# A change to a kernel

A Trainium2 kernel in Tile. Each change is traced through the code before it is run; then its result is given, and at the end why.

## The inputs

From the reference program:

~~~python
D_MODEL = 1024
BATCH = 1
SEQ = 1024
DEPTH = 1
N_Q_HEADS = 8
HEAD_DIM = 64
N_KV_GROUPS = 2
ATTN_WIDTH = N_Q_HEADS * HEAD_DIM
CMP_BLOCK = 32
CMP_STRIDE = 16
CMP_HIDDEN = 256
SEL_BLOCK = 64
SEL_TOPN = 16
WINDOW = 512
Q_BLOCK = 128
LRU_WIDTH = D_MODEL - ATTN_WIDTH
LRU_BLOCKS = 8
LRU_BLOCK_DIM = LRU_WIDTH // LRU_BLOCKS
CONV_WIDTH = 4
LRU_C = 8.0
IN_WIDTH = ATTN_WIDTH + 6 * N_KV_GROUPS * HEAD_DIM + 3 * N_Q_HEADS + 2 * LRU_WIDTH
D_FF = 2816
NORM_EPS = 1e-6
kernel_name = 'hymba_nsa_rglru_macaron_sandwich'
_drawn_inputs = setup_inputs
def setup_inputs(seed: int = 0) -> dict:
    key = jax.random.key(seed)
    keys = iter(jax.random.split(key, 40))
    def nrm(shape, scale):
        return jax.random.normal(next(keys), shape, jnp.float32) * scale
    def gain(n):
        return 1.0 + nrm((DEPTH, n), 0.02)
    D, L = D_MODEL, DEPTH
    u = jax.random.uniform(next(keys), (L, LRU_WIDTH), jnp.float32, minval=0.9, maxval=0.999)
    sig = u ** (1.0 / LRU_C)
    lru_lambda = jnp.log(sig) - jnp.log1p(-sig)
    return {
        'x': nrm((BATCH, SEQ, D), 1.0),
        'ffn1_pre_g': gain(D), 'ffn1_post_g': gain(D),
        'ffn1_w_gate': nrm((L, D, D_FF), D ** -0.5), 'ffn1_w_up': nrm((L, D, D_FF), D ** -0.5),
        'ffn1_w_down': nrm((L, D_FF, D), D_FF ** -0.5),
        'mix_pre_g': gain(D), 'mix_post_g': gain(D),
        'w_in': nrm((L, D, IN_WIDTH), D ** -0.5),
        'cmp_k_pe': nrm((L, CMP_BLOCK, HEAD_DIM), 0.1),
        'cmp_k_w1': nrm((L, CMP_BLOCK * HEAD_DIM, CMP_HIDDEN), (CMP_BLOCK * HEAD_DIM) ** -0.5),
        'cmp_k_w2': nrm((L, CMP_HIDDEN, HEAD_DIM), CMP_HIDDEN ** -0.5),
        'cmp_v_pe': nrm((L, CMP_BLOCK, HEAD_DIM), 0.1),
        'cmp_v_w1': nrm((L, CMP_BLOCK * HEAD_DIM, CMP_HIDDEN), (CMP_BLOCK * HEAD_DIM) ** -0.5),
        'cmp_v_w2': nrm((L, CMP_HIDDEN, HEAD_DIM), CMP_HIDDEN ** -0.5),
        'conv_w': nrm((L, CONV_WIDTH, LRU_WIDTH), CONV_WIDTH ** -0.5),
        'conv_b': nrm((L, LRU_WIDTH), 0.01),
        'lru_w_a': nrm((L, LRU_BLOCKS, LRU_BLOCK_DIM, LRU_BLOCK_DIM), LRU_BLOCK_DIM ** -0.5),
        'lru_b_a': nrm((L, LRU_WIDTH), 0.01),
        'lru_w_x': nrm((L, LRU_BLOCKS, LRU_BLOCK_DIM, LRU_BLOCK_DIM), LRU_BLOCK_DIM ** -0.5),
        'lru_b_x': nrm((L, LRU_WIDTH), 0.01),
        'lru_lambda': lru_lambda,
        'attn_out_g': gain(ATTN_WIDTH), 'lru_out_g': gain(LRU_WIDTH),
        'w_out': nrm((L, D, D), D ** -0.5),
        'ffn2_pre_g': gain(D), 'ffn2_post_g': gain(D),
        'ffn2_w_gate': nrm((L, D, D_FF), D ** -0.5), 'ffn2_w_up': nrm((L, D, D_FF), D ** -0.5),
        'ffn2_w_down': nrm((L, D_FF, D), D_FF ** -0.5),
    }
def setup_inputs(seed=0):
    import zlib
    import numpy as np
    out = dict(_drawn_inputs(seed))
    spreads = {}
    factors = {'ffn1_pre_g': 3.48,
     'ffn1_post_g': 5.428,
     'mix_pre_g': 3.009,
     'mix_post_g': 13.101,
     'cmp_k_pe': 8.0,
     'lru_b_a': 54.135,
     'lru_b_x': 41.422,
     'attn_out_g': 23.895,
     'lru_out_g': 25.622,
     'ffn2_pre_g': 19.656,
     'ffn2_post_g': 36.445,
     'cmp_v_pe': 5.31,
     'conv_b': 4.517}
    for name, (base, spread) in spreads.items():
        noise = np.random.default_rng([zlib.crc32(name.encode()), seed]).standard_normal(out[name].shape)
        drawn = base * np.exp(spread * noise) if base else spread * noise
        out[name] = __import__('jax').numpy.asarray(drawn.astype(out[name].dtype))
    for name, factor in factors.items():
        out[name] = (out[name] * factor).astype(out[name].dtype)
    return out
~~~

## The kernel

This version passes the check below.

~~~python
from contextlib import ExitStack
import concourse.bass as bass
import concourse.tile as tile
from concourse import mybir
from concourse._compat import with_exitstack
from concourse.masks import make_identity
F32 = mybir.dt.float32
F32R = mybir.dt.float32r
BF16 = mybir.dt.bfloat16
AF = mybir.ActivationFunctionType
OP = mybir.AluOpType
PSUM = bass.MemoryType.PSUM
DRAM = bass.MemoryType.DRAM
D = 1024
T = 1024
HT = 512
DFF = 2816
NH = 8
DH = 64
NC = 63
LRU = 512
EPS = 1e-6
NEG = -1.0e32
CAP = 1.0e28
NP = 11
WR, WH, WS = 4, 6, 3
EARLY = 2
PJ, SC, PT_, SB, PTB = 2, 3, 2, 4, 4
SKEW = 2
LAG = 2
GELU_C = 0.7978845608028654
COL = dict(q=0, kc=512, vc=640, ks=768, vs=896, kw=1024, vw=1152, gl=1280, xr=1304, xg=1816)
@with_exitstack
def layer(ctx: ExitStack, tc: tile.TileContext, I: dict, out: bass.AP):
    nc = tc.nc
    def pool(stack, name, **kw):
        kw.setdefault("reuse_waits", "tile")
        return stack.enter_context(tc.tile_pool(name=name, bufs=1, **kw))
    const = pool(ctx, "const")
    small = pool(ctx, "small")
    wp = pool(ctx, "wp")
    dram = pool(ctx, "dram", space=DRAM, reuse_waits="pool")
    tt = nc.vector.tensor_tensor
    idt = const.tile([128, 128], F32, name="idt")
    make_identity(nc, idt)
    mhalf = const.tile([128, 1], F32, name="mhalf")
    nc.vector.memset(mhalf, -0.5)
    ones = const.tile([128, 1], F32, name="ones")
    nc.vector.memset(ones, 1.0)
    banks = {}
    def psum(stack, name, *groups):
        banks.clear()
        for i, tags in enumerate(groups):
            pl = pool(stack, f"{name}{i}", space=PSUM)
            banks.update({tag: (pl, n) for tag, n in tags.items()})
    def ptile(tag):
        pl, n = banks[tag]
        return pl.tile([128, 512], F32, name=tag, bufs=n)
    def either(cycle=[]):
        names = [t for t in ("pa", "pb") if t in banks] or ["sc", "pt"]
        cycle.append(0)
        return ptile(names[len(cycle) % 2])
    plan = [("ffn1_pre_g", 8), ("mix_pre_g", 8), ("ffn2_pre_g", 8), ("attn_out_g", 4), ("lru_out_g", 4),
            ("conv_b", 4), ("lru_b_a", 4), ("lru_b_x", 4), ("lru_lambda", 4), ("conv_w", 16)]
    PCOL = {}
    par = const.tile([128, 64], F32, name="par")
    def load_params():
        rows = const.tile([64, 128], F32, name="rows")
        at = 0
        for name, n in plan:
            src = I[name][0]
            src = src.rearrange("w (k p) -> (w k) p", p=128) if name == "conv_w" else src.rearrange("(k p) -> k p", p=128)
            nc.gpsimd.dma_start(rows[at:at + n, :], src)
            PCOL[name] = at
            at += n
        pp = either()
        nc.tensor.transpose(pp[:, :64], rows, idt[:64, :64])
        nc.vector.tensor_copy(par, pp[:, :64])
    def pcol(name, k):
        return par[:, PCOL[name] + k:PCOL[name] + k + 1]
    def bcast_row(dst, vec, scale):
        nc.gpsimd.dma_start(dst, bass.AP(tensor=vec.tensor, offset=vec.offset, ap=[[0, 128], [1, D]]))
        if scale != 1.0:
            nc.vector.tensor_scalar(dst, dst, scale, None, op0=OP.mult)
    def stat(name, shape=(128, 1), bufs=8):
        return small.tile(list(shape), F32, name=name, bufs=bufs)
    def rsqrt_mean(ss, n):
        v = stat("v")
        nc.vector.tensor_scalar(v, ss, 1.0 / n, EPS, op0=OP.mult, op1=OP.add)
        r = stat("r")
        nc.gpsimd.tensor_tensor(r, v, mhalf, op=OP.pow)
        return r
    def rms_scale(src, pl):
        junk = pl.tile([128, D], BF16, name="junk")
        ss = stat("ss")
        nc.scalar.activation(junk, src, AF.Square, accum_out=ss)
        return rsqrt_mean(ss, D)
    def split(hi, lo, src, sc=None):
        if sc is None:
            nc.scalar.activation(hi, src, AF.Copy)
            tt(lo, src, hi.bitcast(F32), op=OP.subtract)
        else:
            nc.scalar.activation(hi, src, AF.Copy, scale=sc)
            nc.vector.scalar_tensor_tensor(lo, src, sc, hi.bitcast(F32), op0=OP.mult, op1=OP.subtract)
    def halves(src, n=512, eng=None):
        w = wp.tile([128, 2, 512], F32R, name="wh", bufs=WH)
        if eng is None:
            split(w[:, 0, :n], w[:, 1, :n], src)
        else:
            eng.tensor_copy(w[:, 0, :n], src)
            tt(w[:, 1, :n], src, w[:, 0, :n].bitcast(F32), op=OP.subtract)
        return w
    def raw():
        return wp.tile([128, 2, 512], F32, name="wr", bufs=WR)
    def mm3(p, a, b, start, stop):
        nc.tensor.matmul(p, a[0], b[0], start=start, stop=False)
        nc.tensor.matmul(p, a[0], b[1], start=False, stop=False)
        nc.tensor.matmul(p, a[1], b[0], start=False, stop=stop)
    def cols(w, k, n=128):
        return w[:, 0, k * n:(k + 1) * n], w[:, 1, k * n:(k + 1) * n]
    def transposed(rows, dt, tag=None):
        p = ptile(tag) if tag else either()
        for t in range(4):
            nc.tensor.transpose(p[:, t * 128:(t + 1) * 128], rows[t][:, dt * 128:(dt + 1) * 128], idt)
        return p
    def then(*gens):
        for g in gens:
            yield from g
    def residual(pl, h, f, g, src, dst, norm):
        for t in range(4):
            rs = slice(h * HT + t * 128, h * HT + (t + 1) * 128)
            x = pl.tile([128, D], F32, name="xres")
            nc.sync.dma_start(x, src[rs])
            r = rms_scale(f[t], pl)
            nc.vector.scalar_tensor_tensor(f[t], f[t], r, g, op0=OP.mult, op1=OP.mult)
            yield
            tt(f[t], f[t], x, op=OP.add)
            nc.sync.dma_start(dst[rs], f[t])
            if norm:
                r = rms_scale(f[t], pl)
                nc.vector.tensor_scalar(f[t], f[t], r, None, op0=OP.mult)
            yield
    def run(gen):
        for _ in gen:
            pass
    def merge(*gens):
        live = [[g, n, 0] for g, n in gens]
        while live:
            it = min(live, key=lambda v: (v[2] + 0.5) / v[1])
            it[2] += 1
            if it[2] > it[1] + 1 or next(it[0], live) is live:
                live.remove(it)
    def rows_of(pl, name):
        return [pl.tile([128, D], F32, name=f"{name}{t}") for t in range(4)]
    hid = dram.tile([2, NP, 2, 128, HT], F32, name="hid")
    spill = dram.tile([EARLY, 2, 2, 128, HT], F32, name="spill")
    turn = [0]
    class Ffn:
        def __init__(self, name, gname, wg, wu, wd, gpost, src, dst, norm):
            self.name, self.g = name, gname
            self.Wgu = [I[w][0].rearrange("(k p) f -> p k f", p=128) for w in (wg, wu)]
            self.Wd = I[wd][0].rearrange("(k p) d -> p k d", p=128)
            self.gpost, self.src, self.dst, self.norm = I[gpost][0], src, dst, norm
            self.XH, self.A, self.pair = {}, {}, {}
            self.sws, self.shid, self.sxc = ExitStack(), ExitStack(), ExitStack()
            self.ws = pool(self.sws, "ws" + name)
            self.xa, self.xf, self.xd, self.ap, self.at = (
                pool(self.shid, n + name) for n in ("xa", "xf", "xd", "ap", "at"))
        def hat(self, pl, i, k, a, b=None, op=None, eng=None):
            if b is not None:
                s = self.xf.tile([128, HT], F32, name="xs", bufs=2)
                eng.tensor_tensor(s, a, b, op=op)
                a = s
            x = self.XH[i, k] = pl.tile([128, 2, HT], F32R, name=f"xh{i}_{k}", tag=f"xh{i}_{k}")
            split(x[:, 0], x[:, 1], a)
        def part(self, rows, dt, h):
            p = transposed(rows, dt)
            if dt < 4:
                x = self.xf.tile([128, HT], F32, name=f"x{h}_{dt}")
            else:
                if h == 0:
                    self.pair[dt] = self.xd.tile([128, 2, HT], F32, name="xp", tag=f"xh6_{dt - 4}")
                x = self.pair[dt][:, h]
            nc.scalar.activation(x, p, AF.Copy, scale=pcol(self.g, dt))
            return x
        def build0(self, rows):
            A = self.A
            for k in range(4):
                for dt in (k, k + 4):
                    A[dt] = self.part(rows, dt, 0)
                self.hat(self.xa, 5, k, A[k], A[k + 4], OP.add, nc.vector)
                self.hat(self.xa, 3, k, A[k])
        def build1(self, rows, close):
            A, B = self.A, {}
            xb = pool(self.shid, "xb" + self.name)
            for k in range(4):
                B[k + 4] = self.part(rows, k + 4, 1)
                self.hat(xb, 1, k, A[k], B[k + 4], OP.add, nc.vector)
                yield
            for k in range(4):
                self.hat(xb, 7, k, A[k + 4], B[k + 4], OP.subtract, nc.gpsimd)
                B[k] = self.part(rows, k, 1)
                yield
            close()
            xc = pool(self.sxc, "xc" + self.name, side="right")
            for k in range(4):
                self.hat(xc, 4, k, B[k + 4])
                yield
            for k in range(4):
                self.hat(xc, 2, k, B[k], B[k + 4], OP.add, nc.vector)
                yield
            for k in range(4):
                self.hat(self.xd, 6, k, B[k], A[k], OP.subtract, nc.gpsimd)
                yield
        def wsum(self, a, b, op, every):
            s = self.ws.tile([128, 512], F32, name="ws", bufs=WS)
            turn[0] += 1
            (nc.vector if turn[0] % every == 0 else nc.gpsimd).tensor_tensor(s, a, b, op=op)
            return s
        def load(self, m, f, js=(0, 1)):
            r = {}
            for j in js:
                r[j] = raw()
                nc.sync.dma_start(r[j].rearrange("p a (k n) -> p (a k) n", k=4),
                                  self.Wgu[m][:, :, (f + j * NP) * 128:(f + j * NP + 1) * 128])
            return r
        def prod(self, i, a, b=None, op=None):
            w = halves(self.wsum(a, b, op, 5) if op else a)
            q = either()
            for k in range(4):
                mm3(q, cols(w, k), (self.XH[i, k][:, 0], self.XH[i, k][:, 1]), k == 0, k == 3)
            return q
        def keep(self, name):
            return self.ap.tile([128, HT], F32, name=name, bufs=2)
        def first(self, r):
            b12, b22 = r[1][:, 0], r[1][:, 1]
            a, b, d = self.keep("ca"), self.keep("cb"), self.keep("cd")
            nc.scalar.activation(a, self.prod(5, b22), AF.Copy)
            q = self.prod(3, b12, b22, OP.subtract)
            nc.scalar.activation(b, q, AF.Copy)
            tt(d, q, a, op=OP.add)
            return a, b, d
        def rest(self, r, a, b):
            b11, b21, b12, b22 = r[0][:, 0], r[0][:, 1], r[1][:, 0], r[1][:, 1]
            g = self.keep("cg")
            q = self.prod(1, b11, b22, OP.add)
            tt(g, q, a, op=OP.subtract)
            tt(b, q, b, op=OP.add)
            tt(g, self.prod(7, b21, b22, OP.add), g, op=OP.add)
            q = self.prod(4, b21, b11, OP.subtract)
            tt(g, q, g, op=OP.add)
            nc.scalar.activation(a, q, AF.Copy)
            yield 0, 0, g
            q = self.prod(2, b11)
            tt(a, q, a, op=OP.add)
            tt(b, b, q, op=OP.subtract)
            yield 1, 0, a
            tt(b, self.prod(6, b11, b12, OP.add), b, op=OP.add)
            yield 1, 1, b
        def silu(self, S, h, j, c):
            S[h, j] = self.at.tile([128, HT], F32, name=f"S{h}{j}")
            nc.scalar.activation(S[h, j], c, AF.Silu)
        def product(self, S, f, h, j, c):
            tt(S[h, j], S[h, j], c, op=OP.mult)
            nc.sync.dma_start(hid[h, f, j], S[h, j])
        def early(self):
            for f in range(EARLY):
                S = {}
                for m in range(2):
                    a, b, d = self.first(self.load(m, f, (1,)))
                    nc.sync.dma_start(spill[f, m, 0], a)
                    nc.sync.dma_start(spill[f, m, 1], b)
                    if m == 0:
                        self.silu(S, 0, 1, d)
                    else:
                        self.product(S, f, 0, 1, d)
                    yield
        def hidden(self):
            for f in range(NP):
                S = {}
                for m in range(2):
                    r = self.load(m, f)
                    if f < EARLY:
                        a, b = self.keep("ca"), self.keep("cb")
                        nc.sync.dma_start(a, spill[f, m, 0])
                        nc.sync.dma_start(b, spill[f, m, 1])
                        outs = []
                    else:
                        a, b, d = self.first(r)
                        outs = [(0, 1, d)]
                    for v in then(outs, self.rest(r, a, b)):
                        if m == 0:
                            self.silu(S, *v)
                        else:
                            self.product(S, f, *v)
        def down(self, under=None, beside=None):
            self.shid.close()
            self.sxc.close()
            sp, s1, s0, sh = (ExitStack() for _ in range(4))
            if under:
                under()
            rp = pool(sp, "rp" + self.name, side="right")
            f1 = {1: rows_of(pool(s1, "f1" + self.name, side="right"), "f1_")}
            f1[0] = rows_of(pool(s0, "f0" + self.name, side="right"), "f0_")
            hp = [pool(sh, "ha" + self.name), pool(sh, "hb" + self.name)]
            g = rp.tile([128, D], F32, name="gpost")
            bcast_row(g, self.gpost, 0.5)
            def res(h):
                return residual(rp, h, f1[h], g, self.src, self.dst, self.norm)
            self.products(hp, f1, lambda: run(res(0)), beside(f1[0]) if beside else ())
            sh.close()
            self.sws.close()
            return f1, res(1), sp, s1, s0
        def products(self, hp, f1, done, beside):
            Wd, T_ = self.Wd, {}
            def load(i, j, f):
                T_[i, j, f] = x = hp[(i, j) == (2, 2) or f > 7].tile([128, HT], F32, name=f"h{max(i, j)}{i * j}_{f}")
                nc.sync.dma_start(x, hid[i - 1, f, j - 1])
            XA = {1: ((1, 1), (2, 2), OP.add), 2: ((2, 1), (2, 2), OP.add), 3: ((1, 1),), 4: ((2, 2),),
                  5: ((1, 1), (1, 2), OP.add), 6: ((2, 1), (1, 1), OP.subtract), 7: ((1, 2), (2, 2), OP.subtract)}
            WB = {1: ((1, 1), (2, 2), OP.add), 2: ((1, 1),), 3: ((1, 2), (2, 2), OP.subtract),
                  4: ((2, 1), (1, 1), OP.subtract), 5: ((2, 2),), 6: ((1, 1), (1, 2), OP.add),
                  7: ((2, 1), (2, 2), OP.add)}
            AHEAD = {3: (2, 2), 4: (2, 1)}
            def prod(i, tag, side=()):
                X = [ptile(tag) for _ in range(4)]
                side = iter(side)
                for f in range(NP):
                    if i == 5:
                        load(1, 1, f)
                        load(1, 2, f)
                    v = XA[i]
                    t = [T_[*ij, f] for ij in v[:2]] if len(v) == 3 else T_[*v[0], f]
                    x = halves(self.wsum(*t, v[2], 4) if len(v) == 3 else t)
                    v, r = WB[i], raw()
                    if i in (6, 7):
                        nc.sync.dma_start(r, Wd[:, f + (i == 7) * NP].rearrange("p (j n) -> p j n", j=2))
                    else:
                        for n, (k, j) in enumerate(v[:2]):
                            nc.sync.dma_start(r[:, n], Wd[:, f + (k - 1) * NP, (j - 1) * 512:j * 512])
                    w = halves(self.wsum(r[:, 0], r[:, 1], v[2], 4) if len(v) == 3 else r[:, 0])
                    if i in AHEAD:
                        load(*AHEAD[i], f)
                    for t in range(4):
                        mm3(X[t], cols(x, t), (w[:, 0], w[:, 1]), f == 0, f == NP - 1)
                    next(side, None)
                for _ in side:
                    pass
                return X
            def L(h, t):
                return f1[h][t][:, 0:512]
            def R(h, t):
                return f1[h][t][:, 512:1024]
            for t, X in enumerate(prod(5, "pa")):
                nc.scalar.activation(L(0, t), X, AF.Copy)
            for t, X in enumerate(prod(3, "pb")):
                nc.scalar.activation(R(1, t), X, AF.Copy)
                tt(R(0, t), X, L(0, t), op=OP.add)
            for t, X in enumerate(prod(1, "pa")):
                tt(L(0, t), X, L(0, t), op=OP.subtract)
                tt(R(1, t), X, R(1, t), op=OP.add)
            for t, X in enumerate(prod(7, "pb")):
                tt(L(0, t), X, L(0, t), op=OP.add)
            for t, X in enumerate(prod(4, "pa")):
                tt(L(0, t), X, L(0, t), op=OP.add)
                nc.scalar.activation(L(1, t), X, AF.Copy)
            done()
            for t, X in enumerate(prod(2, "pb")):
                tt(L(1, t), X, L(1, t), op=OP.add)
                tt(R(1, t), R(1, t), X, op=OP.subtract)
            for t, X in enumerate(prod(6, "pa", beside)):
                tt(R(1, t), X, R(1, t), op=OP.add)
    X = I["x"][0]
    h1 = dram.tile([T, D], F32, name="h1")
    h2 = dram.tile([T, D], F32, name="h2")
    dq = [[dram.tile([128, 2, HT], F32, name=f"dq{h}{c}") for c in range(4)] for h in range(2)]
    dy = [[dram.tile([8, 128, 256], F32, name=f"dy{h}{pr}") for pr in range(2)] for h in range(2)]
    dl = [dram.tile([512, HT], F32, name=f"dl{h}") for h in range(2)]
    K2 = {which: dram.tile([128, T], F32, name="d" + which) for which in ("kc", "vc")}
    fps, sr1, sr0 = (ExitStack() for _ in range(3))
    psum(fps, "psf", dict(pa=4), dict(pb=4))
    F1 = Ffn("1", "ffn1_pre_g", "ffn1_w_gate", "ffn1_w_up", "ffn1_w_down", "ffn1_post_g", X, h1, True)
    r1p = pool(sr1, "r1", side="right")
    r0p = pool(sr0, "r0", side="right")
    def load_norm(pl, h):
        rows = rows_of(pl, "x")
        for t in range(4):
            nc.sync.dma_start(rows[t], X[h * HT + t * 128:h * HT + (t + 1) * 128])
        for t in range(4):
            r = rms_scale(rows[t], r1p)
            nc.vector.tensor_scalar(rows[t], rows[t], r, None, op0=OP.mult)
        return rows
    rows0 = load_norm(r0p, 0)
    load_params()
    F1.build0(rows0)
    rows1 = load_norm(r1p, 1)
    sr0.close()
    merge((F1.build1(rows1, sr1.close), 20), (F1.early(), 2 * EARLY))
    F1.hidden()
    def to_T(pl, rows, res, tag):
        for dt in range(8):
            p = transposed(rows, dt, tag)
            x = pl.tile([128, 2, HT], F32R, name=f"xT{dt}")
            split(x[:, 0], x[:, 1], p, pcol("mix_pre_g", dt))
            res.append(x)
            yield
    sxta, eps_ = ExitStack(), ExitStack()
    xT = [[], []]
    f1, res1, srp, sf1, sf0 = F1.down(lambda: xT.append(pool(sxta, "xta", side="right")),
                                      lambda rows: to_T(xT[2], rows, xT[0], "pb"))
    sf0.close()
    fps.close()
    psum(eps_, "pse", dict(sc=SC, av=1), dict(pj=PJ, pt=PT_))
    skv, sxtb, sep, slk, slp, scp = (ExitStack() for _ in range(6))
    kv = pool(skv, "kv")
    KA = kv.tile([128, 2, 2, T], F32R, name="KA")
    V = kv.tile([128, 8, 2, 2, 128], F32R, name="V")
    KC = kv.tile([128, 2, 64], F32R, name="KC")
    VC = kv.tile([64, 2, 128], F32R, name="VC")
    gates = kv.tile([128, 8, 24], F32, name="gates")
    DS = kv.tile([128, 1024], F32, name="DS")
    DW = kv.tile([128, 640], F32, name="DW")
    DC = kv.tile([128, 128], F32, name="DC")
    qsc = kv.tile([128, 4], F32, name="qsc")
    def tables():
        nc.vector.memset(KC.bitcast(F32)[:, :, 63:64], 0.0)
        nc.vector.memset(VC.bitcast(F32), 0.0)
        for h in range(NH):
            nc.vector.memset(qsc[(h % 2) * 64:(h % 2) * 64 + 64, h // 2:h // 2 + 1], 2.0 ** (h - 2))
        for tl, n, step, base in ((DS, 1024, 1, -896), (DW, 640, 1, -512), (DC, 128, 16, -865)):
            nc.gpsimd.iota(tl, pattern=[[step, n]], base=base, channel_multiplier=-1,
                           allow_small_or_imprecise_dtypes=True)
            nc.gpsimd.affine_select(tl, tl, pattern=[[-step, n]], compare_op=OP.is_ge, fill=NEG, base=-base,
                                    channel_multiplier=1)
        nc.gpsimd.affine_select(DW, DW, pattern=[[1, 640]], compare_op=OP.is_ge, fill=NEG, base=511 - 512,
                                channel_multiplier=-1)
    Win = I["w_in"][0].rearrange("(k p) f -> p k f", p=128)
    def pipeline(tasks):
        def prep(c):
            if c is None:
                return None
            c0, n = c
            r = raw()
            if n < 128:
                nc.sync.dma_start(r[:, 0, :8 * n].rearrange("p (k n) -> p k n", k=8), Win[:, :, c0:c0 + n])
                return halves(r[:, 0, :8 * n], 8 * n, nc.gpsimd)
            nc.sync.dma_start(r.rearrange("p a (k n) -> p (a k) n", k=4), Win[:, :, c0:c0 + n])
            return [halves(r[:, a], 512, nc.gpsimd) for a in range(2)]
        nxt = prep(tasks[0][0])
        for i, (_, steps) in enumerate(tasks):
            w = nxt
            if i + 1 < len(tasks):
                nxt = prep(tasks[i + 1][0])
            yield from steps(w)
    def at(name, c=0, n=128):
        return COL[name] + c * 128, n
    def chain(p, w, h):
        for dt in range(8):
            mm3(p, cols(w[dt // 4], dt % 4), (xT[h][dt][:, 0], xT[h][dt][:, 1]), dt == 0, dt == 7)
            yield
    def in_cmp(h, which):
        def steps(w):
            p = ptile("pj")
            yield from chain(p, w, h)
            c = ep.tile([128, HT], F32, name="cv")
            nc.scalar.activation(c, p, AF.Copy)
            nc.sync.dma_start(K2[which][:, h * HT:(h + 1) * HT], c)
        return at(which), steps
    def in_key(h, br):
        def steps(w):
            p = ptile("pj")
            yield from chain(p, w, h)
            tl = ep.tile([128, 2, HT], F32R, name="tl", bufs=2)
            split(tl[:, 0], tl[:, 1], p)
            for g in range(2):
                for j in range(2):
                    nc.sync.dma_start(KA.bitcast(F32)[j * 64:(j + 1) * 64, g, br, h * HT:(h + 1) * HT],
                                      tl.bitcast(F32)[g * 64:(g + 1) * 64, j, :])
        return at(("ks", "kw")[br]), steps
    def in_query(h, c):
        def steps(w):
            p = ptile("pj")
            yield from chain(p, w, h)
            tl = ep.tile([128, 2, HT], F32R, name="tl", bufs=2)
            split(tl[:, 0], tl[:, 1], p, qsc[:, c:c + 1])
            nc.sync.dma_start(dq[h][c], tl.bitcast(F32))
        return at("q", c), steps
    def in_val(h, b):
        def steps(w):
            p = ptile("pj")
            yield from chain(p, w, h)
            c = ep.tile([128, HT], F32, name="cv")
            nc.scalar.activation(c, p, AF.Copy)
            yield
            yield
            pt = ptile("pt")
            for t in range(4):
                nc.tensor.transpose(pt[:, t * 128:(t + 1) * 128], c[:, t * 128:(t + 1) * 128], idt)
            pv = pt.rearrange("p (t g d) -> p t g d", t=4, g=2)
            split(V[:, h * 4:h * 4 + 4, b, :, 0:64], V[:, h * 4:h * 4 + 4, b, :, 64:128], pv)
        return at(("vs", "vw")[b]), steps
    def in_gate(h):
        def steps(w):
            p = ptile("pj")
            for dt in range(8):
                mm3(p[:24], cols(w, dt, 24), (xT[h][dt][:, 0], xT[h][dt][:, 1]), dt == 0, dt == 7)
                yield
            c = ep.tile([128, HT], F32, name="cv")
            nc.scalar.activation(c[:24], p[:24], AF.Exp, scale=-1.0)
            yield
            yield
            pt = ptile("pt")
            for t in range(4):
                nc.tensor.transpose(pt[:, t * 24:(t + 1) * 24], c[:24, t * 128:(t + 1) * 128], idt[:24, :24])
            g = gates[:, h * 4:h * 4 + 4].rearrange("p t n -> p (t n)")
            nc.vector.tensor_scalar(g, pt[:, :96], 1.0, None, op0=OP.add)
            nc.vector.reciprocal(g, g)
        return at("gl", 0, 24), steps
    lk = pool(slk, "lk")
    hx = lk.tile([128, 4, 3], F32, name="hx")
    hst = lk.tile([128, 4], F32, name="hst")
    lc = lk.tile([128, 8, 4], F32, name="lc")
    ab, ey, s_, z_, acc_, mx, ncs, cs = (lc[:, i] for i in range(8))
    gw = lk.tile([128, 2, 2, 4, 128], F32R, name="gw")
    ep = pool(sep, "ep")
    def lru_constants(lp):
        nc.vector.memset(hx, 0.0)
        nc.vector.memset(hst, 0.0)
        lam = par[:, PCOL["lru_lambda"]:PCOL["lru_lambda"] + 4]
        nc.scalar.activation(ab, lam, AF.Abs)
        nc.scalar.activation(ey, ab, AF.Exp, scale=-1.0)
        nc.vector.tensor_scalar(s_, ey, 2.0, None, op0=OP.add)
        nc.vector.reciprocal(s_, s_)
        tt(s_, s_, ey, op=OP.mult)
        tt(z_, s_, s_, op=OP.mult)
        nc.vector.tensor_scalar(acc_, z_, 1.0 / 17, 1.0 / 15, op0=OP.mult, op1=OP.add)
        for d in (13, 11, 9, 7, 5, 3, 1):
            tt(acc_, acc_, z_, op=OP.mult)
            nc.vector.tensor_scalar(acc_, acc_, 1.0 / d, None, op0=OP.add)
        tt(acc_, acc_, s_, op=OP.mult)
        nc.vector.tensor_scalar(mx, lam, -1.0, 0.0, op0=OP.mult, op1=OP.max)
        nc.vector.scalar_tensor_tensor(acc_, acc_, 2.0, mx, op0=OP.mult, op1=OP.add)
        nc.vector.tensor_scalar(ncs, acc_, 8.0, None, op0=OP.mult)
        nc.vector.tensor_scalar(cs, acc_, -8.0, None, op0=OP.mult)
        for j, name in enumerate(("lru_w_a", "lru_w_x")):
            graw = lp.tile([128, 4, 128], F32, name="asq")
            nc.vector.memset(graw, 0.0)
            src = I[name][0].rearrange("(c b) d e -> b d c e", b=2)
            for b in range(2):
                nc.sync.dma_start(graw[b * 64:(b + 1) * 64, :, b * 64:(b + 1) * 64], src[b])
            split(gw[:, j, 0], gw[:, j, 1], graw)
    class Lru:
        def __init__(self, lp, h):
            self.lp, self.h = lp, h
            self.r = lk.tile([128, 4, HT], F32, name="lr")
            self.i, self.xc = (lp.tile([128, 4, HT], F32, name=n) for n in ("li", "lxc"))
            self.xs = {}
        def conv(self, c):
            def steps(w):
                p = ptile("pj")
                yield from chain(p, w, self.h)
                xr = self.lp.tile([128, 3 + HT], F32, name="xr")
                nc.vector.tensor_copy(xr[:, 0:3], hx[:, c])
                nc.scalar.activation(xr[:, 3:], p, AF.Copy)
                nc.vector.tensor_copy(hx[:, c], xr[:, HT:HT + 3])
                xc = self.xc[:, c]
                nc.vector.tensor_scalar(xc, xr[:, 3:], pcol("conv_w", 12 + c), pcol("conv_b", c),
                                        op0=OP.mult, op1=OP.add)
                for w in (2, 1, 0):
                    nc.vector.scalar_tensor_tensor(xc, xr[:, w:w + HT], pcol("conv_w", w * 4 + c), xc,
                                                   op0=OP.mult, op1=OP.add)
                xs = self.xs[c] = ep.tile([128, 2, HT], F32R, name="tl", bufs=2)
                split(xs[:, 0], xs[:, 1], xc)
            return at("xr", c), steps
        def gate(self, c):
            def steps(_):
                xs = self.xs[c]
                for j, bn, to in ((0, "lru_b_a", self.r), (1, "lru_b_x", self.i)):
                    p = ptile("pj")
                    mm3(p, (gw[:, j, 0, c], gw[:, j, 1, c]), (xs[:, 0], xs[:, 1]), True, True)
                    nc.scalar.activation(to[:, c], p, AF.Identity, bias=pcol(bn, c))
                    yield
            return None, steps
        def scan(self):
            r, i, xc = self.r, self.i, self.xc
            for g in (r, i):
                nc.scalar.activation(g, g, AF.Sigmoid)
            yield
            for c in range(4):
                nc.gpsimd.tensor_tensor(xc[:, c], xc[:, c], i[:, c], op=OP.mult)
                nc.scalar.activation(i[:, c], r[:, c], AF.Exp, scale=cs[:, c:c + 1])
                nc.scalar.activation(r[:, c], r[:, c], AF.Tanh, scale=ncs[:, c:c + 1])
                yield
                nc.vector.tensor_scalar(r[:, c], r[:, c], 0.0, None, op0=OP.max)
                a2 = self.lp.tile([128, HT], F32, name="asq")
                nc.scalar.activation(a2, i[:, c], AF.Square)
                nc.vector.scalar_tensor_tensor(r[:, c], a2, 1.0, r[:, c], op0=OP.add, op1=OP.mult)
                yield
            nc.scalar.activation(r, r, AF.Sqrt)
            yield
            for c in range(4):
                tt(xc[:, c], xc[:, c], r[:, c], op=OP.mult)
                nc.vector.tensor_tensor_scan(r[:, c], i[:, c], xc[:, c], hst[:, c:c + 1], op0=OP.mult, op1=OP.add)
                nc.vector.tensor_copy(hst[:, c:c + 1], r[:, c, HT - 1:HT])
                yield
        def out(self, c):
            def steps(w):
                p = ptile("pj")
                yield from chain(p, w, self.h)
                gelu(p, (128, HT), lk, self.r[:, c], self.r[:, c])
                nc.sync.dma_start(dl[self.h][c * 128:(c + 1) * 128], self.r[:, c])
            return at("xg", c), steps
    def gelu(p, shape, tp, out_, half):
        sq = tp.tile(list(shape), F32, name="gq")
        nc.scalar.activation(sq, p, AF.Square)
        nc.vector.tensor_scalar(sq, sq, 0.044715, 1.0, op0=OP.mult, op1=OP.add)
        tt(sq, sq, p, op=OP.mult)
        nc.scalar.activation(sq, sq, AF.Tanh, scale=GELU_C)
        nc.vector.scalar_tensor_tensor(sq, sq, 1.0, p, op0=OP.add, op1=OP.mult)
        if half is None:
            nc.vector.tensor_scalar(out_, sq, 0.5, None, op0=OP.mult)
        else:
            nc.vector.scalar_tensor_tensor(out_, half, 0.5, sq, op0=OP.mult, op1=OP.mult)
    def compress(cp, which, pe, w1, w2):
        pr = cp.tile([16, 128], F32, name="pr")
        nc.sync.dma_start(pr, pe.rearrange("(j r) d -> j (r d)", r=2))
        pp = ptile("pt")
        nc.tensor.transpose(pp[:, :16], pr, idt[:16, :16])
        peT = cp.tile([128, 2, 8], F32, name="peT")
        nc.vector.tensor_copy(peT.rearrange("p a j -> p (a j)"), pp[:, :16])
        AL = [cp.tile([128, 2, 8, 2 * NC], F32R, name="AL", bufs=2) for _ in range(2)]
        for g in range(2):
            kk = cp.tile([128, T], F32, name="kk")
            for r in range(2):
                nc.sync.dma_start(kk[r * 64:(r + 1) * 64], K2[which][g * 64:(g + 1) * 64])
            for a in range(2):
                A2 = cp.tile([128, 8, NC], F32, name="A2", bufs=2)
                for r in range(2):
                    src = kk[r * 64:(r + 1) * 64].rearrange("p (n s) -> p n s", s=2)[:, :, r]
                    tt(A2[r * 64:(r + 1) * 64], src.rearrange("p (n j) -> p j n", j=8)[:, :, a:a + NC],
                       peT[r * 64:(r + 1) * 64, a, :, None].to_broadcast([64, 8, NC]), op=OP.add)
                split(AL[a][:, 0, :, g * NC:(g + 1) * NC], AL[a][:, 1, :, g * NC:(g + 1) * NC], A2)
                yield
        W1 = w1.rearrange("(j p) n -> p j n", p=128)
        def prep(j):
            r = raw()
            nc.sync.dma_start(r.rearrange("p a (k n) -> p (a k) n", k=2), W1[:, j:j + 4, :])
            return [halves(r[:, x], 512, nc.gpsimd) for x in range(2)]
        nxt = prep(0)
        yield
        yield
        ph = ptile("pj")
        for j0 in range(0, 16, 4):
            ws = nxt
            for x in range(2):
                for k in range(2):
                    j = j0 + x * 2 + k
                    st = [AL[j // 8][:, y, j % 8] for y in range(2)]
                    mm3(ph[:2 * NC, :256], st, cols(ws[x], k, 256), j == 0, j == 15)
                if x == 0 and j0 < 12:
                    nxt = prep(j0 + 4)
                yield
        yield
        hc = cp.tile([128, 256], F32, name="hc")
        gelu(ph[:2 * NC, :256], (2 * NC, 256), cp, hc[:2 * NC], None)
        hT = cp.tile([128, 2, 2, 128], F32R, name="hT")
        for f in range(2):
            pt = ptile("pt")
            nc.tensor.transpose(pt[:, :2 * NC], hc[:2 * NC, f * 128:(f + 1) * 128], idt[:2 * NC, :2 * NC])
            split(hT[:, 0, f, :2 * NC], hT[:, 1, f, :2 * NC], pt[:, :2 * NC])
        r = raw()
        nc.sync.dma_start(r[:, 0, :128].rearrange("p (k n) -> p k n", k=2), w2.rearrange("(k p) n -> p k n", p=128))
        w = halves(r[:, 0, :128], 128)
        if which == "kc":
            pk = ptile("pt")
            for f in range(2):
                mm3(pk[:64, :2 * NC], cols(w, f, 64), (hT[:, 0, f, :2 * NC], hT[:, 1, f, :2 * NC]), f == 0, f == 1)
            tl = cp.tile([64, 2, 2 * NC], F32R, name="ktl")
            split(tl[:, 0], tl[:, 1], pk[:64, :2 * NC])
            for j in range(2):
                nc.sync.dma_start(KC.bitcast(F32)[j * 64:(j + 1) * 64, :, 0:NC],
                                  tl.bitcast(F32)[:, j].rearrange("p (g n) -> p g n", g=2))
        else:
            for g in range(2):
                pk = ptile("pt")
                gs = slice(g * NC, (g + 1) * NC)
                for f in range(2):
                    mm3(pk[:NC, :64], (hT[:, 0, f, gs], hT[:, 1, f, gs]), cols(w, f, 64), f == 0, f == 1)
                split(VC[:NC, g, 0:64], VC[:NC, g, 64:128], pk[:NC, :64])
    lp = pool(slp, "lp")
    lru = Lru(lp, 0)
    tables()
    lru_constants(lp)
    merge((pipeline([in_key(0, 0), in_key(0, 1), in_cmp(0, "kc"), in_cmp(0, "vc"), lru.conv(0), lru.conv(1),
                     lru.gate(0), lru.conv(2), lru.gate(1), lru.conv(3), lru.gate(2), in_query(0, 0), lru.gate(3)]), 82), (res1, 20))
    merge((pipeline([in_val(0, 0), in_val(0, 1), in_gate(0), in_query(0, 1),
                     in_query(0, 2), in_query(0, 3)]), 60), (lru.scan(), 30))
    slp.close()
    xtb = pool(sxtb, "xtb")
    run(to_T(xtb, f1[1], xT[1], "pt"))
    sf1.close()
    srp.close()
    cp = pool(scp, "cp")
    run(pipeline([in_cmp(1, "kc"), in_cmp(1, "vc")]))
    merge((pipeline([lru.out(c) for c in range(4)] + [in_key(1, 0), in_key(1, 1)]), 48),
          (then(compress(cp, "kc", I["cmp_k_pe"][0], I["cmp_k_w1"][0], I["cmp_k_w2"][0]),
                compress(cp, "vc", I["cmp_v_pe"][0], I["cmp_v_w1"][0], I["cmp_v_w2"][0])), 30))
    scp.close()
    sxta.close()
    lp = pool(slp, "lp1")
    lru = Lru(lp, 1)
    def branches(i):
        nsel, nwin = 128 * (i + 1), min(128 * (i + 1), 640)
        return (64, nsel, nwin)
    def front(ap, u):
        h, hd, pr = u["at"]
        g, slope = hd // 4, 2.0 ** -(hd + 1)
        Q = ap.tile([128, 2, 256], F32R, name="Q", bufs=3)
        for r in range(2):
            nc.sync.dma_start(Q.bitcast(F32)[r * 64:(r + 1) * 64],
                              dq[h][hd // 2][(hd % 2) * 64:(hd % 2) * 64 + 64, :, pr * 256:(pr + 1) * 256])
        sums = stat("sums", (128, 2, 3))
        nmax = stat("nmax", (128, 2, 3))
        u["S"] = S = {}
        for br in range(3):
            for k in range(2):
                i = h * 4 + pr * 2 + k
                ts = slice(k * 128, (k + 1) * 128)
                n = branches(i)[br]
                end = 128 * (i + 1)
                rhs, tab, w = ((KC[:, g], DC[:, 56 - 8 * i:120 - 8 * i], 64),
                               (KA[:, g, 0, 0:end], DS[:, 1024 - end:], 512 + 512 * h),
                               (KA[:, g, 1, end - n:end], DW[:, 640 - n:], 512 + 128 * h))[br]
                s = ap.tile([128, w], F32, name=f"s{br}", bufs=SB)
                nm = nmax[:, k, br:br + 1]
                for a in range(0, n, 512):
                    b = min(a + 512, n)
                    p = ptile("sc")
                    nc.tensor.matmul(p[:, :b - a], Q[:, 0, ts], rhs[:, a:b], start=True, stop=False)
                    nc.tensor.matmul(p[:, :b - a], Q[:, 1, ts], rhs[:, a:b], start=False, stop=True)
                    if a:
                        m0, nm = nm, stat("nm2")
                    nc.vector.tensor_tensor_reduce(s[:, a:b], p[:, :b - a], tab[:, a:b], -slope,
                                                   m0 if a else CAP, OP.add, OP.min, nm)
                    yield
                nc.scalar.activation(s[:, :n], s[:, :n], AF.Exp, scale=-1.0, bias=nm, accum_out=sums[:, k, br:br + 1])
                S[k, br] = s
        cf = stat("cf", (128, 2, 3))
        nc.vector.tensor_scalar(cf, sums, 1e-30, None, op0=OP.max)
        nc.vector.reciprocal(cf, cf)
        i0 = h * 4 + pr * 2
        tt(cf, cf, gates[:, i0:i0 + 2, hd * 3:hd * 3 + 3], op=OP.mult)
        for br in range(3):
            for k in range(2):
                n = branches(i0 + k)[br]
                nc.gpsimd.tensor_scalar(S[k, br][:, :n], S[k, br][:, :n], cf[:, k, br:br + 1], 1.0,
                                        op0=OP.mult, op1=OP.mult)
    def pieces(i0):
        runs = []
        for br in (1, 2):
            for j in range(i0 + 2):
                ks = [k for k in range(2) if j <= i0 + k and (br == 1 or j >= i0 + k - 4)]
                if ks:
                    runs.append((br, j, ks[0], len(ks)))
        runs.sort(key=lambda v: -v[3])
        res = [[(0, 0, 0, 2)]]
        for v in runs:
            if len(res) == 1 or sum(x[3] for x in res[-1]) + v[3] > 4:
                res.append([])
            res[-1].append(v)
        return res
    def back(ap, u):
        h, hd, pr = u["at"]
        g, S = hd // 4, u["S"]
        i0 = h * 4 + pr * 2
        av = ptile("av")
        work = pieces(i0)
        late = []
        def values(wi, runs, PT, npart):
            at = 0
            for ri, (br, j, k0, nk) in enumerate(runs):
                lhs = V[:, j, br - 1, g] if br else VC[:, g]
                for y in range(2):
                    nc.tensor.matmul(av[:, k0 * 128:(k0 + nk) * 128], lhs, PT[:npart, y, at:at + nk * 128],
                                     start=(wi == 0 and y == 0),
                                     stop=(wi == len(work) - 1 and ri == len(runs) - 1 and y == 1))
                at += nk * 128
        for wi, runs in enumerate(work):
            pt = ptile("pt")
            PT = ap.tile([128, 2, 512], F32R, name="PT", bufs=PTB)
            npart = 128 if runs[0][0] else 64
            at = 0
            for br, j, k0, nk in runs:
                for k in range(k0, k0 + nk):
                    lo_ = max(0, i0 + k - 4) if br == 2 else 0
                    nc.tensor.transpose(pt[:npart, at:at + 128], S[k, br][:, (j - lo_) * npart:(j - lo_ + 1) * npart],
                                        idt)
                    at += 128
            split(PT[:npart, 0, :at], PT[:npart, 1, :at], pt[:npart, :at])
            late.append((wi, runs, PT, npart))
            if len(late) > LAG:
                values(*late.pop(0))
            yield
        for v in late:
            values(*v)
        o = ap.tile([128, 256], F32, name="avo", bufs=2)
        nc.scalar.activation(o, av[:, :256], AF.Copy)
        nc.sync.dma_start(dy[h][pr][hd], o)
    def attention(ap, units, filler, quota):
        for n in range(len(units) + SKEW):
            gens = []
            if n < len(units):
                h, _, pr = units[n]["at"]
                gens.append((front(ap, units[n]), sum(-(-m // 512) for k in range(2) for m in branches(h * 4 + pr * 2 + k))))
            if n >= SKEW:
                u = units[n - SKEW]
                gens.append((back(ap, u), len(pieces(u["at"][0] * 4 + u["at"][2] * 2))))
            gens.append((filler, quota))
            merge(*gens)
        run(filler)
    Wo = I["w_out"][0].rearrange("(k p) d -> p k d", p=128)
    def out_group(om, h, grp, m, first, ts=(0, 4)):
        n = (ts[1] - ts[0]) * 128
        ys = []
        sq = om.tile([128, HT], F32, name="ysq")
        for f in range(4):
            y = om.tile([128, 2, HT], F32, name="ya")
            if grp == 0:
                for pr in range(ts[0] // 2, ts[1] // 2):
                    at_ = pr * 256 - ts[0] * 128
                    for e in range(2):
                        nc.sync.dma_start(y[e * 64:(e + 1) * 64, :, at_:at_ + 256],
                                          dy[h][pr][2 * f + e].rearrange("(j d) t -> d j t", j=2))
                nc.gpsimd.tensor_tensor(y[:, 0, :n], y[:, 0, :n], y[:, 1, :n], op=OP.add)
            else:
                nc.sync.dma_start(y[:, 0, :n], dl[h][f * 128:(f + 1) * 128, ts[0] * 128:ts[1] * 128])
            yh = om.tile([128, 2, HT], F32R, name="yh", bufs=4)
            split(yh[:, 0, :n], yh[:, 1, :n], y[:, 0, :n], pcol(("attn_out_g", "lru_out_g")[grp], f))
            if f == 0:
                nc.scalar.activation(sq[:, :n], y[:, 0, :n], AF.Square)
            else:
                nc.scalar.activation(y[:, 0, :n], y[:, 0, :n], AF.Square)
                nc.gpsimd.tensor_tensor(sq[:, :n], sq[:, :n], y[:, 0, :n], op=OP.add)
            ys.append(yh)
            yield
        ps = ptile("pj")
        for t in range(n // 128):
            nc.tensor.matmul(ps[:, t:t + 1], sq[:, t * 128:(t + 1) * 128], ones, start=True, stop=True)
        ssb = stat("ssb", (128, 4))
        nc.vector.tensor_copy(ssb[:, :n // 128], ps[:, :n // 128])
        rs = [rsqrt_mean(ssb[:, t:t + 1], 512) for t in range(n // 128)]
        for dh in range(2):
            w = []
            for f in range(0, 4, 2):
                r = raw()
                nc.sync.dma_start(r, Wo[:, grp * 4 + f:grp * 4 + f + 2, dh * 512:(dh + 1) * 512])
                w += [halves(r[:, k], 512, nc.gpsimd) for k in range(2)]
            for t in range(n // 128):
                p = ptile("pj")
                for f in range(4):
                    mm3(p, cols(ys[f], t), (w[f][:, 0], w[f][:, 1]), f == 0, f == 3)
                    yield
                d = m[ts[0] + t][:, dh * 512:(dh + 1) * 512]
                if first if isinstance(first, bool) else first[t]:
                    nc.scalar.activation(d, p, AF.Copy, scale=rs[t])
                else:
                    nc.vector.scalar_tensor_tensor(d, p, rs[t], d, op0=OP.mult, op1=OP.add)
    sat0, sat1, som, soy, sm0, sm1 = (ExitStack() for _ in range(6))
    ap = pool(sat0, "at0", side="right")
    attention(ap, [{"at": (0, hd, pr)} for hd in range(NH) for pr in range(2)], pipeline(
        [in_val(1, 0), in_val(1, 1), in_gate(1), lru.conv(0), lru.conv(1), lru.gate(0), lru.conv(2), lru.gate(1),
         lru.conv(3), lru.gate(2), in_query(1, 0), lru.gate(3), in_query(1, 1), (None, lambda _: lru.scan()),
         in_query(1, 2), in_query(1, 3)] + [lru.out(c) for c in range(4)]), 8)
    for s in (slp, sxtb, sep, slk, sat0):
        s.close()
    ap = pool(sat1, "at1")
    om = pool(som, "om", side="right")
    gm = om.tile([128, D], F32, name="gpost")
    bcast_row(gm, I["mix_post_g"][0], 1.0)
    m1 = rows_of(pool(sm1, "m1", side="right"), "m")
    oy = pool(soy, "oy", side="right")
    m0 = rows_of(pool(sm0, "m0", side="right"), "m")
    def res(h, m):
        return residual(om, h, m, gm, h1, h2, True)
    attention(ap, [{"at": (1, hd, pr)} for pr in range(2) for hd in range(NH)], then(
        out_group(oy, 0, 1, m0, True), out_group(oy, 0, 0, m0, False), res(0, m0),
        out_group(oy, 1, 0, m1, True, (0, 2))), 6)
    sat1.close()
    skv.close()
    F2 = Ffn("2", "ffn2_pre_g", "ffn2_w_gate", "ffn2_w_up", "ffn2_w_down", "ffn2_post_g", h2, out, False)
    F2.build0(m0)
    run(out_group(oy, 1, 1, m1, (False, False, True, True)))
    run(out_group(oy, 1, 0, m1, False, (2, 4)))
    sm0.close()
    soy.close()
    def close():
        for s in (sm1, som):
            s.close()
    merge((then(res(1, m1), F2.build1(m1, close)), 28), (F2.early(), 2 * EARLY))
    eps_.close()
    fps = ExitStack()
    psum(fps, "psg", dict(pa=4), dict(pb=4))
    F2.hidden()
    _, res1, srp, sf1, sf0 = F2.down()
    run(res1)
    sf0.close()
    sf1.close()
    srp.close()
    fps.close()
_INS = ['x', 'ffn1_pre_g', 'ffn1_post_g', 'ffn1_w_gate', 'ffn1_w_up', 'ffn1_w_down', 'mix_pre_g', 'mix_post_g',
        'w_in', 'cmp_k_pe', 'cmp_k_w1', 'cmp_k_w2', 'cmp_v_pe', 'cmp_v_w1', 'cmp_v_w2', 'conv_w', 'conv_b',
        'lru_w_a', 'lru_b_a', 'lru_w_x', 'lru_b_x', 'lru_lambda', 'attn_out_g', 'lru_out_g', 'w_out',
        'ffn2_pre_g', 'ffn2_post_g', 'ffn2_w_gate', 'ffn2_w_up', 'ffn2_w_down']
def kernel(**inputs):
    import numpy as np
    import concourse.bacc as bacc
    from concourse.bass_utils import run_bass_kernel_spmd
    nc = bacc.Bacc("TRN2", target_bir_lowering=False, num_devices=1)
    arrays, aps = {}, {}
    for name in _INS:
        a = np.ascontiguousarray(inputs[name])
        arrays["in_" + name] = a
        aps[name] = nc.dram_tensor("in_" + name, a.shape, mybir.dt.from_np(a.dtype), kind="ExternalInput").ap()
    out = nc.dram_tensor("out_0", (1, T, D), F32, kind="ExternalOutput").ap()
    with tile.TileContext(nc, schedule_with_timeline_sim=True) as tc:
        layer(tc, aps, out[0])
    r = run_bass_kernel_spmd(nc, [arrays], core_ids=[0])
    return r.results[0]["out_0"]
~~~

## The check

Each version is built for the chip and then run in the instruction-level simulator with its race detector on. The run must end, and the outputs must be finite and agree with the reference within bounds. A version can fail by a data race, a semaphore race, a deadlock, NaN or inf, wrong values, a read of memory that it has not written, or a refusal by the build. The simulator fills memory that was never written with NaN and refuses most reads of bytes that still belong to an earlier tile. Tile gives a tile its slot at its first write; tiles of one tag take their slots in the order in which the code first writes them, while other ready work may be reordered; a deadlock over slots is found when the kernel is built.

## Change 1, to the kernel above

~~~diff
--- before.py
+++ after.py
@@ -70,7 +70,7 @@
         for name, n in plan:
             src = I[name][0]
             src = src.rearrange("w (k p) -> (w k) p", p=128) if name == "conv_w" else src.rearrange("(k p) -> k p", p=128)
-            nc.gpsimd.dma_start(rows[at:at + n, :], src)
+            nc.scalar.dma_start(rows[at:at + n, :], src)
             PCOL[name] = at
             at += n
         pp = either()
@@ -390,8 +390,8 @@
             r = rms_scale(rows[t], r1p)
             nc.vector.tensor_scalar(rows[t], rows[t], r, None, op0=OP.mult)
         return rows
+    load_params()
     rows0 = load_norm(r0p, 0)
-    load_params()
     F1.build0(rows0)
     rows1 = load_norm(r1p, 1)
     sr0.close()
@@ -843,12 +843,21 @@
                 nc.gpsimd.tensor_tensor(sq[:, :n], sq[:, :n], y[:, 0, :n], op=OP.add)
             ys.append(yh)
             yield
-        ps = ptile("pj")
-        for t in range(n // 128):
-            nc.tensor.matmul(ps[:, t:t + 1], sq[:, t * 128:(t + 1) * 128], ones, start=True, stop=True)
-        ssb = stat("ssb", (128, 4))
-        nc.vector.tensor_copy(ssb[:, :n // 128], ps[:, :n // 128])
-        rs = [rsqrt_mean(ssb[:, t:t + 1], 512) for t in range(n // 128)]
+        rs = []
+        def scales():
+            ps = ptile("pt")
+            for t in range(n // 128):
+                nc.tensor.matmul(ps[:, t:t + 1], sq[:, t * 128:(t + 1) * 128], ones, start=True, stop=True)
+            ssb = stat("ssb", (128, 4))
+            nc.vector.tensor_copy(ssb[:, :n // 128], ps[:, :n // 128])
+            rs.extend(rsqrt_mean(ssb[:, t:t + 1], 512) for t in range(n // 128))
+        def put(dh, t, p):
+            d = m[ts[0] + t][:, dh * 512:(dh + 1) * 512]
+            if first[ts[0] + t]:
+                nc.scalar.activation(d, p, AF.Copy, scale=rs[t])
+            else:
+                nc.vector.scalar_tensor_tensor(d, p, rs[t], d, op0=OP.mult, op1=OP.add)
+        wait = []
         for dh in range(2):
             w = []
             for f in range(0, 4, 2):
@@ -860,11 +869,13 @@
                 for f in range(4):
                     mm3(p, cols(ys[f], t), (w[f][:, 0], w[f][:, 1]), f == 0, f == 3)
                     yield
-                d = m[ts[0] + t][:, dh * 512:(dh + 1) * 512]
-                if first if isinstance(first, bool) else first[t]:
-                    nc.scalar.activation(d, p, AF.Copy, scale=rs[t])
-                else:
-                    nc.vector.scalar_tensor_tensor(d, p, rs[t], d, op0=OP.mult, op1=OP.add)
+                wait.append((dh, t, p))
+                if (dh, t) == (0, 0):
+                    continue
+                if (dh, t) == (0, 1):
+                    scales()
+                while wait:
+                    put(*wait.pop(0))
     sat0, sat1, som, soy, sm0, sm1 = (ExitStack() for _ in range(6))
     ap = pool(sat0, "at0", side="right")
     attention(ap, [{"at": (0, hd, pr)} for hd in range(NH) for pr in range(2)], pipeline(
@@ -883,14 +894,14 @@
     def res(h, m):
         return residual(om, h, m, gm, h1, h2, True)
     attention(ap, [{"at": (1, hd, pr)} for pr in range(2) for hd in range(NH)], then(
-        out_group(oy, 0, 1, m0, True), out_group(oy, 0, 0, m0, False), res(0, m0),
-        out_group(oy, 1, 0, m1, True, (0, 2))), 6)
+        out_group(oy, 0, 1, m0, [True] * 4), out_group(oy, 0, 0, m0, [False] * 4), res(0, m0),
+        out_group(oy, 1, 0, m1, [True] * 4, (0, 2))), 8)
     sat1.close()
     skv.close()
     F2 = Ffn("2", "ffn2_pre_g", "ffn2_w_gate", "ffn2_w_up", "ffn2_w_down", "ffn2_post_g", h2, out, False)
     F2.build0(m0)
-    run(out_group(oy, 1, 1, m1, (False, False, True, True)))
-    run(out_group(oy, 1, 0, m1, False, (2, 4)))
+    run(out_group(oy, 1, 1, m1, [False, False, True, True]))
+    run(out_group(oy, 1, 0, m1, [False] * 4, (2, 4)))
     sm0.close()
     soy.close()
     def close():
~~~

### Trace

1. The hunks in order.
 - `load_params`: the ten DMAs into `rows` (tag `rows`, pool `const`, [64,128]) move from `nc.gpsimd` to `nc.scalar`.
 - `load_params()` moves before `rows0 = load_norm(r0p, 0)`.
 - `out_group`: `ps` moves from tag `pj` to tag `pt` inside `scales()`. `put` and `wait` delay the evacuation of the (0,0) product, and `first` is now indexed as `first[ts[0] + t]`.
 - The call in the second attention passes lists for `first`, and its quota rises from 6 to 8. That affects the trace order of filler code against `back`, hence DRAM tiles `dy`.
 - The two `run(out_group(...))` calls pass lists.

2. DMA engine. The row copies are plain F32 to F32, with no cast or accumulate. The Trainium skill's DMA page ties only cast and accumulate to GpSimd, and a plain DMA from ACT is HWDGE. The destinations at 0,8,16,24,28,32,36,40,44,48 end at 64, so all rows are written before `nc.tensor.transpose(pp[:, :64], rows, ...)`. Closed by the plan's sum of 64.

3. Moved `load_params()`. Does anything it needs come later? It uses `idt`, `I`, `banks` (set by `psum(fps, "psf", ...)`) and `par`, all defined earlier. `load_norm` calls no `either()`, so the alternation of `pa` and `pb` is unchanged. `par` is written before `F1.build0` reads `pcol`. Closed.

4. `ps` on `pt`, PT_=2 slots. Is a slot held while something else needs it? `scales()` has no yield: matmuls into columns 0..n/128-1, one copy to `ssb`, then no further use. In `back`, a `pt` tile is also allocated, filled and split without a yield between. No cycle is formed, since a `pt` slot's release depends only on instructions traced before the next `pt` tile. The matmuls have `start=True, stop=True` and nothing accumulates in that bank, so written-bits cause no trouble. Closed by the copy inside `scales()`.

5. Deferred evacuation, PJ=2. First trip (0,0): `p` in slot 0, appended, `continue`. Second trip (0,1): `p` in slot 1, appended; `scales()` uses `pt`; the `while wait` loop then puts both. Third trip (0,2) reuses slot 0 after its reader was traced. With `ts=(0,2)` the third trip is (1,0), likewise after both puts. At (1,0), `(dh, t) == (0, 0)` is false, so it is put at once. The last trip (1,3) or (1,1) empties `wait`. The filler is the only `pj` user in this attention. No slot is needed by its own releaser.

6. Lifetimes of `rs`, `sq`, `ys`. `rs` holds up to 4 tiles of tag `r` (bufs 8), and no residual is traced inside a group, as `then` is sequential. `sq` (`ysq`, one slot) is read by `scales()` before the next group writes it. The `yh` tag has 4 slots for 4 tiles. `put` closes over `ts`, `m`, `first` and `rs`, with `rs` filled before the first call. Closed.

7. `first` indices. For (1,0) with `ts=(0,2)`, indices 0,1 are True: m1[0], m1[1] are written fresh. For (1,1), `[False, False, True, True]` accumulates on 0,1 and writes 2,3 fresh. For (1,0) with `(2,4)`, indices 2,3 are False. m0 is True then False. Every accumulate has an earlier writer.

8. Quota 8. Question: does the faster filler reach a reader of `dy[1][0]` before `back` traces the writer? In `merge`, a generator is stopped when `it[2] > it[1] + 1`, so calls happen for `it[2]` = 1..quota+1. The filler gets 9 calls per iteration of `attention`; with quota 6 it got 7.

9. Filler yields. `out_group` with ts (0,4): 4 from the `f` loop plus 2·4·4 = 32, total 36; the new `continue` sits after the yields and does not change this. Two groups give 72. `res(0, m0)` yields 2 for each of 4 tiles, 8. Total 80. `yield from` chains without spare calls, so call 81 traces f=0 of `out_group(oy, 1, 0, m1, [True] * 4, (0, 2))`, and calls 82, 83 and 84 trace f=1, 2, 3.

10. What they read: `pr` ranges over `range(0, 1)`, so `dy[1][0][2 * f + e]`: heads 0,1; 2,3; 4,5; 6,7. The units are ordered `for pr in range(2) for hd in range(NH)`, so head hd of pr=0 is unit hd, and its `back` runs at iteration n = hd + 2 (SKEW=2). Head 7 is written at n=9 by `nc.sync.dma_start(dy[h][pr][hd], o)`, after the last yield of `back`.

11. By hand, 9 calls each:
 - n=0: calls 1..9.
 - n=4: calls 37..45.
 - n=8: calls 73..81. Call 81 reads heads 0,1, written at n=2,3.
 - n=9: calls 82..90. Call 82 reads heads 2,3 (n=4,5), and call 83 heads 4,5 (n=6,7).
 - Call 84 is the third at n=9: it reads head 6 (written in the finished merge of n=8) and head 7.

 In the old code call 84 = 12·7 is the last of n=11, after n=9, so head 7 was safe there.

12. Order inside n=9. The filler's third call is picked with key (2+0.5)/8 = 0.3125. `back`'s finishing call comes after L yields, with key (L+0.5)/L > 1, where L = `len(pieces(4))`. The smaller key is chosen first, so the read of `dy[1][0][7]` is traced before its write.

13. Consequence. Does Tile repair the order? Tile derives dependencies from access history in trace order, so the read has no writer for those bytes. The later write becomes write-after-read and waits for the read. No race follows, since the pair is ordered, only in the wrong sense. `dy10` slice 7 is a DRAM tile region that nothing wrote earlier: `dy` tiles are written once, only by `back`. The bytes are the simulator's NaN fill. They enter `y[e * 64:(e + 1) * 64]`, then the GpSimd add, `split`, `sq` and the matmuls into m1[0], m1[1], so rows of the result are NaN.

14. The rest. `dl[1]` and `dy[0]` are complete before the second attention, because the first attention's backs and `run(filler)` finish there. `out_group(oy, 1, 0, m1, ..., (2, 4))` runs after all backs. No space totals change.

15. Weighing. The PSUM reshuffle, the index change and the parameter move all hold. The quota change puts the read of head 7 ahead of its only writer, on every schedule since trace order fixes it. The forecast is NaN arising on the way from never-written DRAM. The nearest alternative is the same read being reported as a read of unwritten memory.

Verdict before the run: it produces NaN or inf (chance of passing: 3 in 100).

### Result

The version produced NaN or inf.

~~~text
NonfiniteError: dy10_90 has 32768 nan elements, 100%
~~~

## Trying a fix

Steps 11 to 13 found this fault: `dy10_90` names tile `dy10`, and its 32768 elements at 100% are one 128 by 256 head slice, head 7. The quota of 8 sets it off; a repair must trace call 84 after iteration n=9.

~~~diff
--- before.py
+++ after.py
@@ -896,5 +896,5 @@
     attention(ap, [{"at": (1, hd, pr)} for pr in range(2) for hd in range(NH)], then(
         out_group(oy, 0, 1, m0, [True] * 4), out_group(oy, 0, 0, m0, [False] * 4), res(0, m0),
-        out_group(oy, 1, 0, m1, [True] * 4, (0, 2))), 8)
+        out_group(oy, 1, 0, m1, [True] * 4, (0, 2))), 7)
     sat1.close()
     skv.close()
~~~

Quota 7 gives eight calls per iteration, so n=9 ends with call 80 and calls 81 to 84 fall in n=10, after head 7 is written; the quota still exceeds the old 6. The 100 filler yields fit in 18 iterations. The margin is one iteration. No tile or space total changes; a second fault hidden in the `pt` reuse or deferred `put` is the remaining risk, and it looks small. Chance of passing: 92 in 100.

The patched version passed the check.

The pass confirms that tracing the read of head 7 after its write cures the fault in the simulator; the patched version was not run on a chip. The cause's "must trace call 84 after iteration n=9" is too strong: a place in n=9 after the finishing call of `back` would do. The patch gives up one filler call per iteration. Quota 6 would also mend the order. The other hunks passed together, none tested alone.

## Why change 1 failed

Tile takes dependencies from the order in which the code traces accesses, so a read traced before its only writer makes the write wait and gets never-written DRAM. Before the change the quota of `6` kept the read of the last head two iterations behind its writer in `back`, given `SKEW`, the order of the units and the filler's 80 earlier yields; no dependency holds that read behind its writer once it is traced first. A chip would be harmed too: the DMA would read whatever that DRAM held.

The trace in hindsight. The forecast was right. Steps 11 and 12 decided it, and both hold. The message shows that all 32768 elements that it checked in `dy10` were NaN, and names no instruction; that only head 7 was late rests on steps 10 to 12, and the pass of the patched version, which moves only the filler's calls, agrees with it. Step 13's later path through `y`, `sq` and m1 to the result was not run; the message names only `dy10`. The failing version was built, so the slots of steps 4 to 6 did not deadlock, but its outputs were not compared; the patched version keeps those hunks and passed with all of them together.

To carry over. When a change moves the interleaving of generators that share a tile, count calls to find the iteration and position of each read, and check that its writer is traced earlier.
